# A change to a kernel

A Trainium2 kernel in Tile. Each change is traced through the code before it is run; then its result is given, and at the end why.

## The inputs

From the reference program:

~~~python
D_MODEL = 1024
BATCH = 1
SEQ = 512
DEPTH = 2
HEAD_DIM = 128
N_MEM_TOK = 256
MEM_HEADS = 4
MEM_W = MEM_HEADS * HEAD_DIM
A_GROUPS = ((128, 1), (512, 4), (2048, 16))
N_A_GROUPS = len(A_GROUPS)
A_HEADS = 8
A_W = A_HEADS * HEAD_DIM
B_Q_HEADS = 8
B_KV_HEADS = 2
B_GROUP = B_Q_HEADS // B_KV_HEADS
B_W = B_Q_HEADS * HEAD_DIM
B_KV_W = B_KV_HEADS * HEAD_DIM
MIX_W = A_W
BRANCH_W = MIX_W + MEM_W
IN_A = 3 * N_A_GROUPS * A_W + MEM_W + BRANCH_W
IN_B = B_W + 2 * B_KV_W + MEM_W + BRANCH_W
ROPE_THETA = 500000.0
ROT_DIM_A = HEAD_DIM // 4
AXIAL_THETA = 10000.0
GRID_W = 64
Q_BLOCK = 128
EPS = 1e-6
N_A = (DEPTH + 1) // 2
N_B = DEPTH // 2
kernel_name = 'hybrid_dilated_axial_gqa_encoder'
_drawn_inputs = setup_inputs
def setup_inputs(seed: int = 0) -> dict:
    key = jax.random.key(seed)
    ks = jax.random.split(key, 16)
    nrm = jax.random.normal
    f32 = jnp.float32
    return {
        'x': nrm(ks[0], (BATCH, SEQ, D_MODEL), f32),
        'mem': nrm(ks[1], (BATCH, N_MEM_TOK, D_MODEL), f32),
        'norm_g': 1.0 + 0.01 * nrm(ks[2], (DEPTH, D_MODEL), f32),
        'mem_norm_g': 1.0 + 0.01 * nrm(ks[3], (DEPTH, D_MODEL), f32),
        'w_mem_kv': nrm(ks[4], (DEPTH, D_MODEL, 2 * MEM_W), f32) * D_MODEL ** -0.5,
        'mem_qn_g': 1.0 + 0.01 * nrm(ks[5], (DEPTH, HEAD_DIM), f32),
        'mem_kn_g': 1.0 + 0.01 * nrm(ks[6], (DEPTH, HEAD_DIM), f32),
        'w_out': nrm(ks[7], (DEPTH, BRANCH_W, D_MODEL), f32) * BRANCH_W ** -0.5,
        'w_in_a': nrm(ks[8], (N_A, D_MODEL, IN_A), f32) * D_MODEL ** -0.5,
        'qn_a': 1.0 + 0.01 * nrm(ks[9], (N_A, N_A_GROUPS, HEAD_DIM), f32),
        'kn_a': 1.0 + 0.01 * nrm(ks[10], (N_A, N_A_GROUPS, HEAD_DIM), f32),
        'w_in_b': nrm(ks[11], (N_B, D_MODEL, IN_B), f32) * D_MODEL ** -0.5,
        'qn_b': 1.0 + 0.01 * nrm(ks[12], (N_B, HEAD_DIM), f32),
        'kn_b': 1.0 + 0.01 * nrm(ks[13], (N_B, HEAD_DIM), f32),
    }
def setup_inputs(seed=0):
    import zlib
    import numpy as np
    out = dict(_drawn_inputs(seed))
    spreads = {}
    factors = {'norm_g': 8.0,
     'mem_norm_g': 8.0,
     'mem_qn_g': 8.0,
     'mem_kn_g': 8.0,
     'qn_a': 8.0,
     'kn_a': 8.0,
     'qn_b': 8.0,
     'kn_b': 8.0}
    for name, (base, spread) in spreads.items():
        noise = np.random.default_rng([zlib.crc32(name.encode()), seed]).standard_normal(out[name].shape)
        drawn = base * np.exp(spread * noise) if base else spread * noise
        out[name] = __import__('jax').numpy.asarray(drawn.astype(out[name].dtype))
    for name, factor in factors.items():
        out[name] = (out[name] * factor).astype(out[name].dtype)
    return out
~~~

## The kernel

This version passes the check below. Parts that the changes do not touch are left out, as marked.

~~~python
import math
from contextlib import ExitStack
import numpy as np
import concourse.bass as bass
import concourse.tile as tile
from concourse import mybir
from concourse._compat import with_exitstack
F32 = mybir.dt.float32
F32R = mybir.dt.float32r
AF = mybir.ActivationFunctionType
ALU = mybir.AluOpType
AX = mybir.AxisListType
PSUM = bass.MemoryType.PSUM
DRAM = bass.MemoryType.DRAM
D, S, NM = 1024, 512, 256
EPS = 1e-6
# ... lines 17 to 32 left out
MEM_AT = 5
SET_AT = 22
MEM_B = 12
PREP_Y = 2
ACC_AT = 3
ROW_AT = 9
T2_V = ((2, 0),)
HOW = 'VVVV'
STAT_AT = 1
IDLE = (5, 1, 2)
KV = ((1, 2), (1, 1))
PREP_B = 1
# ... lines 45 to 51 stand in the diff
DIRECT = False
CHUNK_AT = 2
TAB_AT = 13
EN = 1
STEPS_X = 'N.0 N.1 N.2 11.0 11.1 N.3 12.0 N.4 12.1 L.0 U.0 L.1 U.1 S2.0 S2.1 S1.0 S1.1 S3.0 S3.1 S4.0 S4.1 22.0 22.1'
PD = (2, 1, 0, 1, 0, 2, 0, 0, 1, 1, 0, 1, 1, 0, 1, 0, 1, 2, 1, 1, 1, 1, 1)
X_AT = 1
STEPS_B = ('11.0 12.0', '11.1 12.1', 'L.0 U.0', 'L.1 U.1 S2.0 S2.1 S1.0 S1.1 S3.0 S3.1 S4.0 S4.1 22.0 22.1')
EO = ((1, 1), (2, 1), (1, 1), (1, 1, 0, 1, 0, 3, 0, 0, 0, 1, 3, 2))
YB = {'m': (4, 2), 'k': (1, 2, 1), 0: (1, 2, 1), 1: (1, 2, 3)}
Y = [3, 2, 2, 2, 3, 1, 3, 1, 2, 1]
A_ORDER = "01234567mab"
PLAN = ["T2"] * 2 + ["W2", "W1", "W2s"] + ["W2" if c.isdigit() else "W1" for c in A_ORDER[1:]] + ["W2"] + ["O1"] * 2 + ["T2b"] * 2 + ["W1b"] * 7 + ["W2b"] + ["O1"] * 2
T1_DMA = 14
KEEP = {'T2': 7, 'T2b': 4, 'O1': 8, 'W1': 7, 'W2': 8, 'W2s': 8, 'W1b': 8, 'W2b': 8, 'W2c': 8}
class Driver:
    def __init__(self):
# ... lines 69 to 71 left out
        self.after = []
        self.first = []
# ... lines 74 to 76 left out
    def free(self):
        due = [t for t in self.banks if t[0] <= self.slot + 1]
        self.banks = [t for t in self.banks if t[0] > self.slot + 1]
        for _, gen in due:
# ... lines 81 to 84 left out
    def spawn(self, gen, delay=0):
        self.urgent.append([self.slot + delay, gen])
    def later(self, gen, delay=0):
        self.bulk.append([self.slot + delay, gen])
    def late(self, f):
        self.after.append(f)
    def soon(self, f):
        self.first.append(f)
    def _begin(self):
        first, self.first = self.first, []
        for f in first:
# ... lines 96 to 114 left out
        self.after = []
# ... lines 116 to 122 left out
        self.after = []
    def drain(self):
        while self.urgent or self.bulk or self.first or self.banks:
# ... lines 126 to 128 left out
def trunk_kernel(ctx: ExitStack, tc: tile.TileContext, x, mem, wall, norm_g, mem_norm_g, gcol,
                 qn_a, kn_a, qn_b, kn_b, ident_d, mask_d, tab_a, tab_b, out):
    nc = tc.nc
    V, A, G, T = nc.vector, nc.scalar, nc.gpsimd, nc.tensor
    pool = ctx.enter_context(tc.tile_pool(name="pool", bufs=1))
    small = ctx.enter_context(tc.tile_pool(name="small", bufs=8))
    psum = ctx.enter_context(tc.tile_pool(name="psum", bufs=4, space=PSUM))
    dram = ctx.enter_context(tc.tile_pool(name="dram", bufs=4, space=DRAM))
    ctx.enter_context(tc.manual_schedule())
    drv = Driver()
    def big(dt=F32, name="big"):
        return pool.tile([128, 2048], dt, tag="big", name=name, bufs=NBIG)
    def m4(dt=F32, name="m4"):
        return pool.tile([128, 1024], dt, tag="m4", name=name, bufs=NM4)
    def s2(dt=F32, name="s2"):
        return pool.tile([128, 512], dt, tag="s2", name=name, bufs=NS2)
    def pj(name="pj"):
        return psum.tile([128, 512], F32, tag="pj", name=name, bufs=4)
    def at(name="at"):
        return psum.tile([128, 512], F32, tag="at", name=name, bufs=4)
    def sm(n, name):
        return small.tile([128, n], F32, tag="sm%d" % n, name=name)
    def split(hi, lo, src, mid=None):
        A.copy(hi, src)
        if mid:
            mid()
        V.tensor_tensor(lo, src, hi.bitcast(F32), ALU.subtract)
    def mm3(o, lh, ll, rh, rl, start, stop):
        T.matmul(o, lh, rh, start=start, stop=False, skip_group_check=True)
        T.matmul(o, lh, rl, start=False, stop=False, skip_group_check=True)
        T.matmul(o, ll, rh, start=False, stop=stop, skip_group_check=True)
# ... lines 160 to 165 stand in the diff
            self.users = {}
            first, d, g = {}, 0, 0
            for c in (2, 0, 1, *range(3, len(PLAN))):
                first[c] = d
                d += 4 if PLAN[c] in ("T2", "T2b", "W1", "W1b") else 2 if PLAN[c] == "O1" else 8
            assert d == wall.shape[0], (d, wall.shape)
            for c, kind in enumerate(PLAN):
                base, d = len(self.items), first[c]
                if kind in GROUPS:
                    units, nb = GROUPS[kind]
                    for u in range(units):
                        for x in (2 * u, 2 * u + 1):
                            self.items.append((c, "P", x))
# ... lines 179 to 184 left out
                else:
# ... lines 186 to 189 left out
                    for k in ORDER:
                        for x in range(n):
                            self.items.append((c, k, x))
                            self.last.append(g)
                            self.need.append(len(self.items))
                            if k[0] == "T":
# ... lines 196 to 201 left out
            self.free_at = self.last[self.items.index((PLAN.index("O1"), "P", 0))] - 3 + BIG_AT
# ... lines 203 to 213 left out
        def dma(self, most=9):
            while self.allocs and self.live < KEEP[self.allocs[0][2]] and most:
                key, d, kind = self.allocs[0]
                if kind == "T2b" and self.g < self.free_at:
                    break
                most -= 1
                self.allocs.pop(0)
                if kind == "T2b":
                    if key[2] % 2 == 0:
                        self.pair = big(name="wb")
                    self.tile[key] = self.pair[:, key[2] % 2 * 1024:key[2] % 2 * 1024 + 1024]
                    self.users[key] = 0
                else:
                    self.live += 1
                    self.tile[key] = m4(name="wl")
# ... lines 229 to 238 stand in the diff
            for n, (key, d) in enumerate(self.sums[:8]):
                if want and key != want:
                    continue
                c, k, x = key
                if k == "T1" and c >= T1_DMA:
                    if not self.ripe(self.load_at, key, force):
                        continue
                    G.dma_start(self.tile[key], wall[d], accum_op=ALU.add)
                elif k == "T1":
                    if not (self.ripe(self.load_at, key, force, FIRST_SUM if c == 2 else None) and self.ripe(self.at, (c, "11", x), force)):
                        continue
                    V.tensor_tensor(self.tile[key], self.tile[key], self.tile[c, "11", x], ALU.add)
                    self.use((c, "11", x))
                elif k == "T2":
# ... lines 253 to 259 left out
                elif k == "T3":
# ... lines 261 to 263 left out
                else:
                    if not (self.ripe(self.lo_at, (c, "21", x), force, 1) and self.ripe(self.at, (c, "T2", x), force)):
                        continue
                    self.tile[key] = self.tile[c, "21", x]
                    G.dma_start(self.tile[key], self.tile[c, "T2", x], accum_op=ALU.add)
                    self.use((c, "T2", x))
                self.at[key] = self.g
                self.sums.pop(n)
                return True
            return False
        def hi(self, force=False):
            i = self.n_hi
            if i >= len(self.items) or not self.ripe(self.at, self.items[i], force, 1 if self.items[i][1] == "T1" and self.items[i][0] < T1_DMA or self.items[i][1] == "T2" and self.items[i][::2] in T2_V else None):
                return False
            if i >= RING and self.last[i - RING] > self.g - (not force and self.items[i - RING][1] != "P"):
                return False
# ... lines 280 to 287 stand in the diff
        def lo(self):
            i = self.n_lo
# ... lines 290 to 297 stand in the diff
            while self.n_lo < n:
                if self.n_hi == self.n_lo:
                    key = self.items[self.n_hi]
                    if key not in self.at:
                        self.dma()
                    while key not in self.at:
                        assert self.sum(True, key) or self.sum(True), (self.g, key)
                    assert self.hi(True), (self.g, key)
                self.lo()
        def advance(self):
            self.g += 1
            self.low()
            self.sum()
            first = self.hi()
# ... lines 312 to 314 left out
            self.rest = first
        def low(self):
            if self.n_lo < self.n_hi and self.hi_at[self.n_lo] < self.g:
                self.lo()
        def catch_up(self):
            self.low()
            if self.rest:
                self.hi()
# ... lines 323 to 326 left out
    W = Weights()
    def chunk(units, nb, group, evac):
        ps = [None] * nb
        for u in range(units):
            w = []
            for h, l in (W.take(), W.take()):
                w += [(h[:, k * 512:(k + 1) * 512], l[:, k * 512:(k + 1) * 512]) for k in range(2)]
            for b in range(nb):
# ... lines 335 to 338 left out
                W.advance()
# ... lines 340 to 342 left out
                W.catch_up()
    n_half = [0]
    PRODUCTS = (("11", 1, True), ("12", 0, True), ("S2", 1, False), ("S1", 0, True), ("S3", 1, False), ("S4", 0, False), ("22", 1, False))
    def s_chunk(n, act, ev, tokens=True, pre=None, half=False, direct=False):
        units, per = n // 256, 1024 // n
        bank, snap = [None, None], {}
        def keep(name, u, b):
            t = snap[name, u] = s2(name="sn")
            A.copy(t, b)
            yield 1
        def add(q, name, u, b):
            t = snap[name, u]
            if q == "22":
                V.tensor_tensor(t, t, b, ALU.subtract)
            else:
                V.tensor_tensor(t, b, t, ALU.subtract if q == "12" else ALU.add)
            yield 1
            yield from ev(q, u, t)
        def last(u, b):
            if not direct:
                t = s2(name="sn")
                A.copy(t, b)
# ... lines 365 to 367 left out
        after = ((keep, "m1"), (add, "11", "m1"), (keep, "u2"), (keep, "m5"), (add, "22", "m5"), (add, "12", "u2"), (last,))
        for i, (a, s, fresh) in enumerate(PRODUCTS):
            while a not in act:
                drv.tick()
            if fresh:
                bank[s] = [pj() for _ in range(units)]
            for x in range(units):
                wh, wo = [t.rearrange("p (k c) -> p k c", c=n) for t in W.take()]
                ah, al = act[a][:, 0], act[a][:, 1]
                for b in range(2):
# ... lines 378 to 384 left out
                    bs = slice(b * 128, (b + 1) * 128)
                    for k in range(per):
                        kk = x * per + k
                        st, sp = fresh and kk == 0 and (units == 2 or b == 0), kk == 3
                        if tokens:
                            mm3(o, ah[:, kk, bs], al[:, kk, bs], wh[:, k], wo[:, k], st, sp)
                        else:
                            mm3(o, wh[:, k, bs], wo[:, k, bs], ah[:, kk], al[:, kk], st, sp)
                drv.free()
                W.advance()
# ... lines 395 to 400 left out
                W.catch_up()
    def rstd_of(ss, n, eps=EPS):
        r = sm(n, "rstd")
        e = sm(n, "mse")
        G.tensor_scalar(e, ss, eps, None, ALU.add)
# ... lines 406 to 410 left out
    tabs = pool.tile([128, 2048], F32, tag="tabs", name="tabs", bufs=1)
# ... lines 412 to 422 left out
        for _ in range(n):
            T.matmul(p, idle[:, 0:128], idle, start=True, stop=True)
    A.activation(small.tile([128, 1], F32, tag="sm1", name="warm"), half[:, 0:1], AF.Exp)
# ... lines 426 to 431 left out
    def norm_1(xb):
        ss = sm(1, "ss")
        A.activation(m4(name="sq"), xb.whole, AF.Square, scale=1.0 / 32.0, accum_out=ss)
        return rstd_of(ss, 1)
    def norm_2(xb, r, row, js=(0, 1)):
        for j in js:
            V.scalar_tensor_tensor(xb[j], xb[j], r, row[j], ALU.mult, ALU.mult)
    def turned(t):
        return t.rearrange("p (k t) -> p k t", k=4)
    def turn4(src):
        p = at("xT")
        for k in range(4):
            T.transpose(p[:, k * 128:(k + 1) * 128], src[:, k * 128:(k + 1) * 128], ident)
        return p.rearrange("p (k t) -> p k t", k=4)
    def nat(b):
        return lambda act, p, k: act.part[p][k][:, b * 128:(b + 1) * 128]
    NAT = [nat(b) for b in range(4)]
    def proj_t(act, sels, evac, pre=None):
        def group(w, u, b, p):
            for x in range(2):
                if pre:
                    pre(u, b, x)
                if pre and u == b == 0:
                    for a, o in ((0, 0), (1, 0), (0, 1)):
                        for k in (2 * x, 2 * x + 1):
                            T.matmul(p, sels[b](act, a, k), w[k][o], start=(k == a == o == 0), stop=False, skip_group_check=True)
# ... lines 458 to 462 left out
    part = {}
    def put_h(H, k, c, src, full=None):
        if c == 0:
            part[k] = big(F32R, "h" + k).rearrange("p (a k t) -> p a k t", a=2, k=4)
        cs = slice(c * 128, (c + 1) * 128)
        hi, lo = part[k][:, 0, :, cs], part[k][:, 1, :, cs]
        def cast():
            A.copy(hi, src)
            if full is not None:
                A.copy(full, src)
        def rest():
            V.tensor_tensor(lo, src if full is None else full, hi.bitcast(F32), ALU.subtract)
            if c:
                H[k] = part[k]
        drv.late(cast)
        drv.soon(rest)
    def plan(H, xb, norm):
        tmp = {}
        def top(k, c):
            src = xb(c)[k == "12"]
            put_h(H, k, c, turn4(src), turned(src))
        def low(c):
            p = [turn4(t) for t in xb(2 + c)]
            drv.late(lambda: [A.copy(turned(t), q) for t, q in zip(xb(2 + c), p)])
        def sums(c):
            tmp["S1", c], tmp["S2", c] = s2(name="xs1"), s2(name="xs2")
            for t, a, b in ((tmp["S1", c], xb(2 + c)[0], xb(2 + c)[1]), (tmp["S2", c], tmp["S1", c], xb(c)[0])):
                V.tensor_tensor(t, a, b, ALU.subtract)
        def put(k, c):
            x, y = xb(c), xb(2 + c)
            if k == "S3":
                V.tensor_tensor(y[0], x[0], y[0], ALU.subtract)
                t = y[0]
            elif k == "S4":
# ... lines 497 to 500 left out
            put_h(H, k, c, turned(t))
        def do(op):
# ... lines 503 to 506 left out
            elif f == "L":
                low(c)
            elif f == "U":
                sums(c)
            elif f in ("11", "12"):
# ... lines 512 to 521 left out
    def head_sq(p, n=4, eps=EPS, out=None):
        ss = sm(n, "hss")
        for j in range(n):
            jk = small.tile([128, 128], F32, tag="junk", name="junk", bufs=2)
            A.activation(jk, p[:, j * 128:(j + 1) * 128], AF.Square, scale=QS, accum_out=ss[:, j:j + 1])
        if out is None:
            return rstd_of(ss, n, eps)
        e = sm(n, "mse")
        G.tensor_scalar(e, ss, eps, None, ALU.add)
        G.tensor_tensor(out, pairs(e), pairs(half[:, 0:n]), ALU.pow)
# ... lines 532 to 535 left out
    def head_mul(p, r, n=4, dst=None):
        xn = (s2(name="xn") if dst is None else dst).rearrange("p (a b) -> p a b", a=4)
        V.tensor_tensor(xn[:, 0:n], p.rearrange("p (a b) -> p a b", a=4)[:, 0:n],
                        r[:, 0:n, None].to_broadcast([128, n, 128]), ALU.mult)
        return xn
    def transpose4(xn, n=4):
        p = at("qT")
        for j in range(n):
            T.transpose(p[:, j * 128:(j + 1) * 128], xn[:, j, :], ident)
        return p.rearrange("p (a b) -> p a b", a=4)
    gq_m = [gc[:, 6 + i:7 + i] for i in range(2)]
    gk_m = [gc[:, 8 + i:9 + i] for i in range(2)]
    class halves(list):
        def __init__(self, t):
            super().__init__((t[:, 0:512], t[:, 512:1024]))
            self.whole = t
    def row_load(name, src):
        t = m4(name="row")
# ... lines 554 to 616 stand in the diff
        yield 1
    def mem_kv(layer, M, pre=None):
# ... lines 619 to 625 stand in the diff
            q = transpose4(xn)
# ... lines 627 to 633 stand in the diff
        proj_t(M, NAT[:2], ev_k, pre)
        proj_t(M, NAT[:2], ev_v)
        return kt_, vt_
    def pipeline(n, *stages, ready=None, step=1):
        last = max(k for k, _, _ in stages)
        for t in range(n + last):
            while ready and t < n and not ready(t):
                yield 1
            for k, f, late in stages:
                if 0 <= t - k < n:
                    if late:
                        drv.late(lambda f=f, i=t - k: f(i))
# ... lines 646 to 648 left out
    def mem_attn(qm, km, vm, put, step, rq):
        sc, pr, pts, tp, oo = {}, {}, {}, {}, {}
        def score(i):
            h, b2 = divmod(i, 2)
            sp = sc[i] = at("sm").rearrange("p (b k) -> p b k", b=2)
            for j in range(2):
                cs = slice((2 * b2 + j) * 128, (2 * b2 + j + 1) * 128)
                mm3(sp[:, j, :], qm[h // 2][0][:, h % 2, cs], qm[h // 2][1][:, h % 2, cs], km[0][:, h, :], km[1][:, h, :], True, True)
        def top(i):
            pr[i] = (sm(2, "nmm"), sm(2, "denm"), s2(name="pm").rearrange("p (b k) -> p b k", b=2))
            h, b2 = divmod(i, 2)
            V.tensor_reduce(pr[i][0], sc[i], axis=AX.X, op=ALU.max, negate=True)
            G.tensor_tensor(pr[i][0], pr[i][0], rq[:, 2 * b2:2 * b2 + 2, h], ALU.mult)
        def exps(i):
# ... lines 663 to 665 left out
            for j in range(2):
                A.activation(pp[:, j], sp[:, j], AF.Exp, bias=nm[:, j:j + 1], scale=rq[:, 2 * b2 + j, h:h + 1], accum_out=den[:, j:j + 1])
        def recip(i):
            V.reciprocal(pr[i][1], pr[i][1])
        def scale(i):
            _, rd, pp = pr[i]
            for j in range(2):
                A.activation(pp[:, j], pp[:, j], AF.Copy, scale=rd[:, j:j + 1])
        def turn(i):
            pp = pr.pop(i)[2]
            pt2 = m4(F32R, "pmT").rearrange("p (a k q) -> p a k q", a=2, k=2)
            pts[i] = [pt2[:, 0], pt2[:, 1]]
            pt = tp[i] = at("pmt").rearrange("p (k q) -> p k q", k=2)
            for k in range(2):
                for j in range(2):
                    T.transpose(pt[:, k, j * 128:(j + 1) * 128], pp[:, j, k * 128:(k + 1) * 128], ident)
        def hi(i):
            A.copy(pts[i][0], tp[i])
        def lo(i):
            V.tensor_tensor(pts[i][1], tp.pop(i), pts[i][0].bitcast(F32), ALU.subtract)
        def pv(i):
# ... lines 687 to 690 left out
            for k in range(2):
                hs = slice(h * 128, (h + 1) * 128)
                mm3(oo[h][:, b2 * 256:b2 * 256 + 256], vm[0][:, k, hs], vm[1][:, k, hs], p[0][:, k], p[1][:, k],
                    k == 0, k == 1)
        def out_(i):
            h, b2 = divmod(i, 2)
            if b2:
                os = put(h)
                A.copy(os, oo.pop(h))
                put(h, os)
        e, r, c, t, v = PB["mem"]
        yield from pipeline(8, (0, score, 0), (v, pv, 0), (t, turn, 0), (r, recip, 0), (c, scale, 0), (e, exps, 0),
                            (0, top, 1), (t, hi, 1), (t, lo, 1), (v, out_, 1), step=step)
    def out_rest(ys, acc, done, evac):
        for n in range(2):
            def group(w, u, b, p):
                cs = slice(b * 128, (b + 1) * 128)
                while any(y is None for y in ys):
                    drv.tick()
                for k in range(4):
                    mm3(p, ys[k][0][:, cs], ys[k][1][:, cs], w[k][0], w[k][1], k == 0, k == 3)
# ... lines 712 to 718 left out
    def gates(od, o_done):
        ys, yf, y_done, YW = [None] * 4, [None, None], set(), {}
        def gate(H, first, g, half=False):
            yt = [[m4(F32R, "y").rearrange("p (h t) -> p h t", h=2) for _ in range(2)] for _ in range(2)] if g == 2 else None
            if g < 2:
                yf[g] = [m4(name="yf") for _ in range(2)]
            def ev(q, u, t):
                i, j = int(q[0]) - 1, int(q[1]) - 1
                h0, ts = first + 2 * j, slice(i * 256, (i + 1) * 256)
                def load():
                    o = s2(name="og")
# ... lines 730 to 732 left out
                th = s2(name="th")
                A.activation(th, t, AF.Tanh, scale=0.5)
                yield 1
                V.scalar_tensor_tensor(th, th, 1.0, t, ALU.add, ALU.mult)
# ... lines 737 to 743 left out
                elif g == 2 and OG_AT > 1:
                    yield OG_AT - 1
                if g < 2:
                    V.tensor_tensor(yf[g][j][:, i * 512:(i + 1) * 512], t, o, ALU.mult)
                    y_done.add((g, i, j))
                    return
                V.tensor_tensor(t, t, o, ALU.mult)
                yield 1
                tv = t.rearrange("p (h t) -> p h t", h=2)
                A.copy(yt[j][0][:, :, ts], tv)
# ... lines 754 to 760 left out
        def prep_y():
# ... lines 762 to 764 left out
            def put(k, src):
                t = big(F32R, "y" + k)
                hi, lo = [[t[:, a * 1024 + j * 512:a * 1024 + (j + 1) * 512] for j in range(2)] for a in range(2)]
                def cast():
                    for j in range(2):
                        A.copy(hi[j], src[j])
                def rest():
                    for j in range(2):
                        V.tensor_tensor(lo[j], src[j], hi[j].bitcast(F32), ALU.subtract)
                    YW[k] = t.rearrange("p (a k t) -> p a k t", a=2, k=4)
                drv.late(cast)
                drv.soon(rest)
            def less(o, a, b):
                for j in range(2):
                    V.tensor_tensor(o[j], a[j], b[j], ALU.subtract)
# ... lines 780 to 789 left out
            s1 = [s2(name="ys") for _ in range(2)]
            s2_ = [s2(name="ys") for _ in range(2)]
# ... lines 792 to 807 left out
    def out_proj(YW, ys, src, evac, tiles, half=False):
        acc, done = {}, set()
        def load():
            for i in range(2):
                for u, t in enumerate(tiles()):
                    nc.sync.dma_start(t, src[2 * i + u])
                    acc[2 * i + u] = halves(t)
# ... lines 815 to 821 left out
        drv.spawn(load(), ACC_AT)
# ... lines 823 to 827 left out
    mb = [halves(m4(name="m")) for _ in range(2)]
    def mem_load(b, j):
        nc.sync.dma_start(mb[b][j], mem[b * 128:(b + 1) * 128, j * 512:(j + 1) * 512])
    mem_load(0, 0)
    W.dma(1)
    mem_load(1, 0)
    W.dma(1)
    mem_load(0, 1)
    W.dma(1)
    mem_load(1, 1)
    W.dma(1)
    row_load("x0", norm_g[0:1, :])
    xt = [m4(name="x") for _ in range(4)]
    for c, n in enumerate(XW):
# ... lines 842 to 844 left out
        W.dma(n)
    tabA = s2(name="tabA")[:, 0:256].rearrange("p (b c d) -> p b c d", b=2, c=4)
    grA = s2(name="grA")[:, 0:192].rearrange("p (s c) -> p s c", s=6)
    def tables():
# ... lines 849 to 851 left out
        nc.sync.dma_start(grA[:, 0:3], qn_a[0:1, :, 0:32].to_broadcast([128, 3, 32]))
        nc.sync.dma_start(grA[:, 3:6], kn_a[0:1, :, 0:32].to_broadcast([128, 3, 32]))
        yield 1
    H, H2 = {}, {}
    xb = [halves(t) for t in xt]
# ... lines 857 to 865 left out
    def setup():
        V.tensor_tensor(gk, gc[:, 0:3], gc[:, 3:6], ALU.mult)
        V.tensor_scalar(gk, gk, QS, None, ALU.mult)
        V.tensor_scalar(gc[:, 6:8], gc[:, 6:8], QS, None, ALU.mult)
        V.memset(gk[0:32, :], 1.0)
        V.tensor_scalar(grA[:, 0:3], grA[:, 0:3], QS, None, ALU.mult)
        yield 1
        for cs_ in range(2):
            G.tensor_tensor(ropeA[:, cs_], tabA[:, cs_, :, None, :].to_broadcast([128, 4, 6, 32]),
                            grA[:, None].to_broadcast([128, 4, 6, 32]), ALU.mult)
            yield 1
    M = Act(NM)
# ... lines 878 to 901 stand in the diff
    drv.spawn(tables(), TAB_AT)
    drv.spawn(setup(), SET_AT)
    v0d = dram.tile([S, D], F32, name="v0d", bufs=1)
    v0w = v0d.rearrange("(p c) d -> c p d", c=4)
    def ev_v0(q, u, t):
# ... lines 907 to 912 stand in the diff
    o_done = set()
    def put_od(i, t=None):
        if t is None:
            return s2(name="o")
        nc.sync.dma_start(od[i], t)
        o_done.add(i)
    qm = [[m4(F32R, "qm").rearrange("p (h t) -> p h t", h=2) for _ in range(2)] for _ in range(2)]
    seen = [0]
    def ev_qm(q, u, t):
        i, j = int(q[0]) - 1, int(q[1]) - 1
        head_sq(t, out=rq_m[:, 2 * i:2 * i + 2, 2 * j:2 * j + 2])
        p = at("qT")
        for n in range(4):
            T.transpose(p[:, n * 128:(n + 1) * 128], t[:, (n % 2 * 2 + n // 2) * 128:(n % 2 * 2 + n // 2 + 1) * 128], ident)
        p = p.rearrange("p (h t) -> p h t", h=2)
        hi, lo = [v[:, :, i * 256:(i + 1) * 256] for v in qm[j]]
        yield from put_norm(p, gq_m[0], hi, lo)
# ... lines 930 to 934 left out
        yield from mem_attn(qm, km, vm, lambda h, t=None: put_od(8 + h, t), MEM_STEP[0], rq_m)
    drv.later(mem_a())
    def head_chunk(h):
        qk0 = m4(name="qk0").rearrange("p (a t) -> p a t", a=2)
        qs = m4(name="qs").rearrange("p (a t) -> p a t", a=2)
        ks = m4(name="ks").rearrange("p (a t) -> p a t", a=2)
        v12 = m4(name="v12").rearrange("p (b a e) -> p b a e", b=4, a=2)
        n_done = [0]
        def ev(q, u, t):
# ... lines 944 to 946 left out
            r = head_sq(t, n)
            if j:
                A.copy(v12[:, b], t[:, 256:512].rearrange("p (a e) -> p a e", a=2))
            yield Y[0]
            xn = head_mul(t, r, n, dst=t)
            ta = small.tile([128, 4, 32], F32, tag="ta", name="ta", bufs=2)
            tb_ = small.tile([128, 4, 32], F32, tag="tb", name="tb", bufs=2)
            G.tensor_tensor(ta[:, 0:n], xn[:, 0:n, 0:32], ropeA[:, 0, b, s0:s0 + n], ALU.mult)
            G.tensor_tensor(tb_[:, 0:n], xn[:, 0:n, 0:32], ropeA[:, 1, b, s0:s0 + n], ALU.mult)
            yield Y[1]
            V.tensor_tensor(xn[:, 0:n, 0:16], ta[:, 0:n, 0:16], tb_[:, 0:n, 16:32], ALU.subtract)
# ... lines 958 to 960 left out
            cs = slice(b * 128, (b + 1) * 128)
            def put():
                if j:
                    A.activation(ks[:, 0, cs], p[:, 0], AF.Copy, scale=gk[:, 1:2])
                    V.tensor_scalar(ks[:, 1, cs], p[:, 1], gk[:, 2:3], None, ALU.mult)
                else:
                    A.copy(qs[:, :, cs], p[:, 1:3])
                    A.copy(qk0[:, 0].rearrange("p (a c) -> p c a", c=4)[:, b], p[:, 0])
                    V.tensor_scalar(qk0[:, 1].rearrange("p (a c) -> p c a", c=4)[:, b], p[:, 3], gk[:, 0:1], None, ALU.mult)
                n_done[0] += 1
            drv.late(put)
# ... lines 972 to 974 left out
    def attn_a(h, qk0, qs, ks, v12, n_done):
        while n_done[0] < 8:
            yield 1
        st = small.tile([128, 2, 2, 4], F32, tag="st", name="st", bufs=2)
        prob = [m4(name="p").rearrange("p (b k) -> p b k", b=4) for _ in range(2)]
        todo = []
        def exps():
            for o, b, c0, c1 in todo:
                A.activation(prob[o][:, b, c0:c1], prob[o][:, b, c0:c1], AF.Exp, bias=st[:, o, 0, b:b + 1],
                             scale=-1.0, accum_out=st[:, o, 1, b:b + 1])
# ... lines 985 to 987 left out
        for o in range(2):
            new = []
            for b2 in range(2):
                sp = at("sa").rearrange("p (b k) -> p b k", b=2)
                mine = []
                for i in range(2):
                    b = 2 * b2 + i
                    cs = slice(b * 128, (b + 1) * 128)
                    if o == 0:
                        lo, hi = max(0, 128 * b - 64), min(S, 128 * b + 192)
                        c0 = lo - (128 * b - 64)
                        c1 = c0 + hi - lo
                        T.matmul(sp[:, i, c0:c1], qk0[:, 0, cs], qk0[:, 1, lo:hi], start=True, stop=True, skip_group_check=True)
                    else:
                        c0, c1 = 0, 256
                        for gg in range(2):
                            T.matmul(sp[:, i, gg * 128:(gg + 1) * 128], qs[:, gg, cs], ks[:, gg, cs],
# ... lines 1005 to 1010 left out
                drv.late(top)
# ... lines 1012 to 1018 left out
        def load_v0():
            v0 = s2(name="v0").rearrange("p (b e) -> p b e", b=4)
            hs = slice(h * 128, (h + 1) * 128)
# ... lines 1022 to 1025 left out
        ds = dram.tile([2, 128, 4, 2], F32, name="ds")
        stp = small.tile([128, 2, 4, 2], F32, tag="stp", name="stp", bufs=2)
        oth = small.tile([128, 2, 4, 2], F32, tag="oth", name="oth", bufs=2)
# ... lines 1029 to 1040 left out
        d = small.tile([128, 2, 8], F32, tag="d", name="d", bufs=2)
        V.tensor_tensor(d[:, 0], nm, own[:, :, 0], ALU.subtract)
        V.tensor_tensor(d[:, 1], nm, oth_[:, :, 0], ALU.subtract)
        e = small.tile([128, 2, 8], F32, tag="e", name="e", bufs=2)
        if EXP_AT:
            yield EXP_AT
        A.activation(e, d, AF.Exp)
        v0 = load_v0()
        yield Y[5]
        w = small.tile([128, 2, 8], F32, tag="w", name="w", bufs=2)
        V.tensor_tensor(w[:, 0], e[:, 0], own[:, :, 1], ALU.mult)
        V.tensor_tensor(w[:, 1], e[:, 1], oth_[:, :, 1], ALU.mult)
# ... lines 1053 to 1056 left out
        c = small.tile([128, 2, 4], F32, tag="c", name="c", bufs=2)
        V.scalar_tensor_tensor(c.rearrange("p o b -> p (o b)"), e[:, 0], 0.5, rd, ALU.mult, ALU.mult)
# ... lines 1059 to 1061 left out
        def scale(o):
            for b in range(4):
                c0, c1 = (64 if o == 0 and b == 0 else 0), (192 if o == 0 and b == 3 else 256)
                if SCALE_A:
                    A.activation(prob[o][:, b, c0:c1], prob[o][:, b, c0:c1], AF.Copy, scale=c[:, o, b:b + 1])
                else:
                    V.tensor_scalar(prob[o][:, b, c0:c1], prob[o][:, b, c0:c1], c[:, o, b:b + 1], None, ALU.mult)
        def turn(o):
            if o:
                parts = [[(b, k) for b in range(4)] for k in range(2)]
                pts[o] = m4(name="pT").rearrange("p (k t) -> p k t", k=2)
            else:
                parts = [[(0, 0), (3, 1), (0, 1), (1, 0)], [(1, 1), (2, 0), (2, 1), (3, 0)]]
                pts[o] = [m4(F32R, "pT") for _ in range(2)]
            for i, part in enumerate(parts):
                pt = at("pt")
                for n, (b, k) in enumerate(part):
                    T.transpose(pt[:, n * 128:(n + 1) * 128], prob[o][:, b, k * 128:(k + 1) * 128], ident)
                def copy(pt=pt, i=i):
                    if o:
                        (V.tensor_copy if i else A.copy)(pts[o][:, i], pt)
                    else:
                        js = slice(i * 512, (i + 1) * 512)
                        split(pts[0][0][:, js], pts[0][1][:, js], pt)
                drv.late(copy)
        def split_v0():
            v = [s2(F32R, "v0").rearrange("p (b e) -> p b e", b=4) for _ in range(2)]
            split(v[0], v[1], v0)
            return v
        def pv(o):
            oo = at("oo")
            if o:
                for b in range(4):
                    cs = slice(b * 128, (b + 1) * 128)
                    for k in range(2):
                        T.matmul(oo[:, cs], v12[:, b, k], pts[o][:, k, cs], start=(k == 0), stop=(k == 1), skip_group_check=True)
            else:
                vh, vl = v0s
                for m in range(4):
                    ms = slice(m * 256, (m + 1) * 256)
                    q = oo[:, (m - 1) * 128:(m + 1) * 128] if m else oo.rearrange("p (b t) -> p b t", b=4)[:, 0:4:3]
                    mm3(q, vh[:, m], vl[:, m], pts[0][0][:, ms], pts[0][1][:, ms], m == 0, m == 3)
            def comb():
                if o:
                    A.copy(rs, oo)
# ... lines 1107 to 1109 left out
            drv.late(comb)
        scale(1)
        yield Y[6]
        scale(0)
# ... lines 1114 to 1124 left out
    for c in A_ORDER:
        if c.isdigit():
            drv.later(attn_a(int(c), *head_chunk(int(c))))
        else:
            if c == "b":
                drv.spawn(prep_y(), PREP_Y)
            gate(H, *{"m": (8, 0), "a": (0, 1), "b": (4, 2)}[c])
    x1d = dram.tile([4, 128, D], F32, name="x1d", bufs=1)
    def row_x1():
        row_load("x1", norm_g[1:2, :])
        yield 1
    drv.spawn(row_x1(), ROW_AT)
    x1b = {}
    prep_b = plan(H2, lambda b: x1b[b], None)
    def ev_o(n, b, x1):
        if n:
            for j in range(2):
                nc.sync.dma_start(x1d[b][:, j * 512:(j + 1) * 512], x1[j])
            r = norm_1(x1)
            yield EN
            norm_2(x1, r, rows["x1"])
# ... lines 1146 to 1152 stand in the diff
    nc.sync.dma_start(tb_raw, tab_b.rearrange("p (c b e) -> p c b e", c=2, b=4))
    grB = s2(name="grB")[:, 0:256].rearrange("p (a e) -> p a e", a=2)
    nc.sync.dma_start(grB[:, 0], qn_b.to_broadcast([128, 128]))
    nc.sync.dma_start(grB[:, 1], kn_b.to_broadcast([128, 128]))
    def setup_b():
        V.tensor_scalar(grB[:, 0], grB[:, 0], QS, None, ALU.mult)
        yield 1
        for qk in (1, 0):
            for cs_ in range(2):
                for b in range(4):
                    V.tensor_tensor(ropeB[:, qk, cs_, b].rearrange("p (h e) -> p h e", h=2),
                                    tb_raw[:, cs_, b:b + 1, :].to_broadcast([128, 2, 64]),
                                    grB[:, qk].rearrange("p (h e) -> p h e", h=2), ALU.mult)
                yield SET_STEP
    drv.spawn(setup_b(), SET_B)
    od_b = dram.tile([12, 128, S], F32, name="odb", bufs=1)
    o_done_b = set()
    def put_ob(i, t=None):
        if t is None:
            return s2(name="o")
        nc.sync.dma_start(od_b[i], t)
        o_done_b.add(i)
    def turn_h(t):
        p = at("qT")
        for n in range(4):
            m = n % 2 * 2 + n // 2
            T.transpose(p[:, n * 128:(n + 1) * 128], t[:, m * 128:(m + 1) * 128], ident)
        return p.rearrange("p (h t) -> p h t", h=2)
    km, vm = mem_kv(1, Ms[1])
    qm_b = [[m4(F32R, "qm").rearrange("p (h t) -> p h t", h=2) for _ in range(2)] for _ in range(2)]
    seen_b = [0]
    def ev_qmb(q, u, t):
        i, j = int(q[0]) - 1, int(q[1]) - 1
        head_sq(t, out=rq_m[:, 2 * i:2 * i + 2, 2 * j:2 * j + 2])
        p = turn_h(t)
        hi, lo = [v[:, :, i * 256:(i + 1) * 256] for v in qm_b[j]]
        yield from put_norm(p, gq_m[1], hi, lo)
# ... lines 1190 to 1194 left out
        yield from mem_attn(qm_b, km, vm, lambda h, t=None: put_ob(8 + h, t), MEM_STEP[1], rq_m)
    drv.later(mem_b())
    def rope_b(t, qk, i, d):
        def v(x):
            return x.rearrange("p (b h e) -> p b h e", b=2, h=2)
        ta, sb = s2(name="ta"), s2(name="sb")
        V.tensor_tensor(v(ta), v(t), ropeB[:, qk, 0, 2 * i:2 * i + 2, None, :].to_broadcast([128, 2, 2, 128]), ALU.mult)
        V.tensor_tensor(v(sb), v(t), ropeB[:, qk, 1, 2 * i:2 * i + 2, None, :].to_broadcast([128, 2, 2, 128]), ALU.mult)
        yield d[1]
        x, ta, sb = [y.rearrange("p (a e) -> p a e", a=4) for y in (t, ta, sb)]
        V.tensor_tensor(x[:, :, 0:64], ta[:, :, 0:64], sb[:, :, 64:128], ALU.subtract)
        V.tensor_tensor(x[:, :, 64:128], ta[:, :, 64:128], sb[:, :, 0:64], ALU.add)
        yield d[2]
    def ev_rot(t, qk, i, hi, lo, d):
        r = head_sq(t)
# ... lines 1210 to 1213 left out
        drv.late(lambda: A.copy(hi, p))
        drv.soon(lambda: V.tensor_tensor(lo, p, hi.bitcast(F32), ALU.subtract))
        yield 1
    kbT = [m4(F32R, "kbT").rearrange("p (h t) -> p h t", h=2) for _ in range(2)]
    vb = [m4(F32R, "vb").rearrange("p (b e) -> p b e", b=4) for _ in range(2)]
    n_rot = [0]
    def ev_kv(q, u, t):
        i, j = int(q[0]) - 1, int(q[1]) - 1
        if j:
            hi, lo = [v[:, 2 * i:2 * i + 2] for v in vb]
            tv = t.rearrange("p (b e) -> p b e", b=2)
            A.activation(hi, tv, AF.Copy, scale=0.5)
            yield 1
            V.scalar_tensor_tensor(lo, tv, 0.5, hi.bitcast(F32), ALU.mult, ALU.subtract)
# ... lines 1228 to 1232 left out
    def attn_b():
        sc, pr, pts, tp, rs, oo = {}, {}, {}, {}, {}, {}
        def score(i):
            h, b = divmod(i, 4)
            qh, ql = qs_b[h // 4]
            cs = slice(b * 128, (b + 1) * 128)
            sc[i] = at("sb")
            mm3(sc[i], qh[h % 4 // 2][:, h % 2, cs], ql[h % 4 // 2][:, h % 2, cs], kbT[0][:, h // 4], kbT[1][:, h // 4], True, True)
        def top(i):
            pr[i] = sm(1, "nmb"), sm(1, "denb"), s2(name="pb")
            V.tensor_reduce(pr[i][0], sc[i], axis=AX.X, op=ALU.max, negate=True)
        def exps(i):
            nm, den, pp = pr[i]
            A.activation(pp, sc.pop(i), AF.Exp, bias=nm, accum_out=den)
        def recip(i):
            V.reciprocal(pr[i][1], pr[i][1])
        def scale(i):
            _, rd, pp = pr[i]
            A.activation(pp, pp, AF.Copy, scale=rd)
        def turn(i):
            b2, j = divmod(i, 2)
            pp = pr.pop(i)[2]
            if j == 0:
                pts[b2] = [m4(F32R, "pbT").rearrange("p (k q) -> p k q", k=4) for _ in range(2)]
            tp[i] = at("ptb").rearrange("p (k q) -> p k q", k=4)
            for k in range(4):
                T.transpose(tp[i][:, k, :], pp[:, k * 128:(k + 1) * 128], ident)
        def hi(i):
            b2, j = divmod(i, 2)
            A.copy(pts[b2][0][:, :, j * 128:(j + 1) * 128], tp[i])
        def lo(i):
            b2, j = divmod(i, 2)
            qs = slice(j * 128, (j + 1) * 128)
            V.tensor_tensor(pts[b2][1][:, :, qs], tp.pop(i), pts[b2][0][:, :, qs].bitcast(F32), ALU.subtract)
        def pv(i):
            h, b = divmod(i, 4)
            if b % 2:
                pT = pts.pop(i // 2)
                o = oo[i] = at("ob")[:, 0:256]
                es = slice(h // 4 * 128, h // 4 * 128 + 128)
# ... lines 1273 to 1364 left out
    return np.eye(128, dtype=np.float32), mask, tab_a, tab_b
# ... lines 1366 to 1391 left out
~~~

## The check

Each version is built for the chip and then run in the instruction-level simulator with its race detector on. The run must end, and the outputs must be finite and agree with the reference within bounds. A version can fail by a data race, a semaphore race, a deadlock, NaN or inf, wrong values, a read of memory that it has not written, or a refusal by the build. The simulator fills memory that was never written with NaN and refuses most reads of bytes that still belong to an earlier tile. Tile gives a tile its slot at its first write; tiles of one tag take their slots in the order in which the code first writes them, while other ready work may be reordered; a deadlock over slots is found when the kernel is built.

## Change 1, to the kernel above

~~~diff
--- before.py
+++ after.py
@@ -45,7 +45,9 @@
 HALF = {'a': 2, 'b': 3, 'o': 0}
 SET_B = 14
 MEM_STEP = (1, 1)
-MEM_D = 4
+MEM_D = 1
+MEM_S = 2
+STORE_AT = 8
 SET_STEP = 3
 SCALE_A = True
 PB = {'mem': (1, 2, 3, 4, 5), 'b': (1, 2, 3, 4, 5)}
@@ -160,6 +162,7 @@
     ORDER = ("11", "21", "T2", "T1", "T3", "22", "T4")
     LOADS = (("11", "11"), ("21", "21"), ("T1", "12"), ("T2", "22"), ("T3", "12"), ("22", "22"))
     GROUPS = {"T2": (2, 2), "T2b": (2, 2), "O1": (1, 4)}
+    HALVES = (slice(0, 512), slice(512, 1024))
     class Weights:
         def __init__(self):
             self.items, self.last, self.need, self.allocs, self.sums = [], [], [], [], []
@@ -229,10 +232,11 @@
                 self.load_at[key] = self.g
                 if key[1][0] != "T":
                     self.at[key] = self.g
-                for cs in self.parts(len(self.tile) == 1):
+                for cs in HALVES if len(self.tile) == 1 else [slice(0, 1024)]:
                     nc.sync.dma_start(self.tile[key][:, cs], wall[d][:, cs])
-        def parts(self, first):
-            return [slice(0, 512), slice(512, 1024)] if first else [slice(0, 1024)]
+        def gains(self, key):
+            c = 2 * key[2] + (8 if PLAN[key[0]] == "T2b" else 0)
+            return [(HALVES[k], mg[:, c + k:c + k + 1]) for k in range(2)]
         def ripe(self, at, key, force, n=None):
             return key in at and (force or self.g - at[key] >= (LEAD if n is None else n))
         def sum(self, force=False, want=None):
@@ -280,8 +284,12 @@
             self.n_hi += 1
             wh = pool.tile([128, 1024], F32R, tag="wh", name="wh", bufs=RING)
             wo = pool.tile([128, 1024], F32R, tag="wo", name="wo", bufs=RING)
-            for cs in self.parts(i == 0):
-                A.copy(wh[:, cs], self.tile[self.items[i]][:, cs])
+            key = self.items[i]
+            if PLAN[key[0]][0:2] == "T2":
+                for cs, g in self.gains(key):
+                    A.activation(wh[:, cs], self.tile[key][:, cs], AF.Copy, scale=g)
+            else:
+                A.copy(wh, self.tile[key])
             self.hi_at.append(self.g)
             self.op.append((wh, wo))
             return True
@@ -290,8 +298,11 @@
             self.n_lo += 1
             wh, wo = self.op[i]
             key = self.items[i]
-            for cs in self.parts(i == 0):
-                V.tensor_tensor(wo[:, cs], self.tile[key][:, cs], wh[:, cs].bitcast(F32), ALU.subtract)
+            if PLAN[key[0]][0:2] == "T2":
+                for cs, g in self.gains(key):
+                    V.scalar_tensor_tensor(wo[:, cs], self.tile[key][:, cs], g, wh[:, cs].bitcast(F32), ALU.mult, ALU.subtract)
+            else:
+                V.tensor_tensor(wo, self.tile[key], wh.bitcast(F32), ALU.subtract)
             self.lo_at[key] = self.g
             self.use(key)
         def ready(self, n):
@@ -554,63 +565,40 @@
         nc.sync.dma_start(t, src.to_broadcast([128, D]))
         rows[name] = halves(t)
     Ms = {}
-    mstat = pool.tile([128, 2, 4, 2], F32, name="mstat")
+    mstat = pool.tile([128, 4, 2], F32, name="mstat")
     mgr = pool.tile([16, 128], F32, name="mgr")
     mg = pool.tile([128, 16], F32, name="mg")
+    mtd = dram.tile([2, 2, 128, 1024], F32R, name="mtd", bufs=1)
     def mem_gain():
         p = at("mgT")
         T.transpose(p[:, 0:16], mgr, ident[0:16, 0:16])
         V.tensor_copy(mg, p[:, 0:16])
-    def mem_stat(layer, b, t):
-        ss, e, r, f = [mstat[:, layer, i] for i in range(4)]
+    def mem_stat(b, t):
+        ss, e, r, f = [mstat[:, i] for i in range(4)]
         A.activation(m4(name="sq"), t.whole, AF.Square, scale=1.0 / 32.0, accum_out=ss[:, b:b + 1])
         if b:
             G.tensor_scalar(e, ss, 4.0, 4.0 * EPS, ALU.mult, ALU.add)
             G.tensor_scalar(f, e, 0.25 * EPS, None, ALU.mult)
             G.tensor_tensor(r, e, half[:, 0:2], ALU.pow)
-    def mem_turn(M, layer, t, b, j, how="A", mid=None):
+    def mem_turn(M, t, b, j, how="V", mid=None):
         p = turn4(t[j])
-        c = 8 * layer + 4 * j
-        hi, lo = [[M.part[a][4 * j + k][:, b * 128:(b + 1) * 128] for k in range(4)] for a in range(2)]
-        hi4, lo4 = [M.tiles[a][j][:, :, b * 128:(b + 1) * 128] for a in range(2)]
-        gb = mg[:, c:c + 4, None].to_broadcast([128, 4, 128])
-        u = turned(s2(name="mt")) if how == "T" else None
-        def cast():
-            if how == "V":
-                V.tensor_tensor(hi4, p, gb, ALU.mult)
-            elif how == "T":
-                V.tensor_tensor(u, p, gb, ALU.mult)
-                A.copy(hi4, u)
-            else:
-                for k in range(4):
-                    A.activation(hi[k], p[:, k], AF.Copy, scale=mg[:, c + k:c + k + 1])
-        def rest():
-            if how == "T":
-                V.tensor_tensor(lo4, u, hi4.bitcast(F32), ALU.subtract)
-                return
-            for k in range(4):
-                V.scalar_tensor_tensor(lo[k], p[:, k], mg[:, c + k:c + k + 1], hi[k].bitcast(F32), ALU.mult, ALU.subtract)
-        if layer == 0:
-            cast()
-            if mid:
-                mid()
-            rest()
-        else:
-            drv.late(cast)
-            drv.soon(rest)
-    def mem_norm(layer):
-        t = [m4(name="m") for _ in range(2)]
-        for b in range(2):
-            nc.sync.dma_start(t[b], mem[b * 128:(b + 1) * 128])
-        t = [halves(v) for v in t]
-        yield MEM_D
+        hi, lo = [M.tiles[a][j][:, :, b * 128:(b + 1) * 128] for a in range(2)]
+        (V.tensor_copy if how == "V" else A.copy)(hi, p)
+        if mid:
+            mid()
+        V.tensor_tensor(lo, p, hi.bitcast(F32), ALU.subtract)
+    def mem_store(M):
+        for a in range(2):
+            for j in range(2):
+                nc.sync.dma_start(mtd[a, j].rearrange("p (k t) -> p k t", k=4), M.tiles[a][j])
+                yield MEM_S
+    def mem_again():
         M = Act(NM)
-        for b in range(2):
-            mem_stat(layer, b, t[b])
-            for j in range(2):
-                mem_turn(M, layer, t[b], b, j)
-                yield 1
-        Ms[layer] = M
+        for j in range(2):
+            for a in range(2):
+                nc.sync.dma_start(M.tiles[a][j], mtd[a, j].rearrange("p (k t) -> p k t", k=4))
+            yield MEM_D
+        Ms[1] = M
     def put_norm(q, gain, hi, lo):
         drv.late(lambda: A.activation(hi, q, AF.Copy, scale=gain))
         drv.soon(lambda: V.scalar_tensor_tensor(lo, q, gain, hi.bitcast(F32), ALU.mult, ALU.subtract))
@@ -619,7 +607,7 @@
         kt_ = [m4(F32R, "kmT").rearrange("p (h t) -> p h t", h=4) for _ in range(2)]
         vt_ = [m4(F32R, "vm").rearrange("p (b e) -> p b e", b=2) for _ in range(2)]
         def ev_k(b, p):
-            r = head_sq(p, eps=mstat[:, layer, 3, b:b + 1])
+            r = head_sq(p, eps=mstat[:, 3, b:b + 1])
             yield KV[layer][0]
             xn = head_mul(p, r)
             yield KV[layer][1]
@@ -627,7 +615,7 @@
             cs = slice(b * 128, (b + 1) * 128)
             yield from put_norm(q, gk_m[layer], kt_[0][:, :, cs], kt_[1][:, :, cs])
         def ev_v(b, p):
-            r = mstat[:, layer, 2, b:b + 1]
+            r = mstat[:, 2, b:b + 1]
             A.activation(vt_[0][:, b], p, AF.Copy, scale=r)
             V.scalar_tensor_tensor(vt_[1][:, b], p, r, vt_[0][:, b].bitcast(F32), ALU.mult, ALU.subtract)
             yield 1
@@ -878,24 +866,24 @@
     warm_up(IDLE[0])
     mem_gain()
     warm_up(IDLE[1])
-    mem_turn(M, 0, mb[0], 0, 0, HOW[0], lambda: W.hi(True))
+    mem_turn(M, mb[0], 0, 0, HOW[0], lambda: W.hi(True))
     warm_up(IDLE[2])
     W.lo()
     W.hi(True)
     W.lo()
     def pre(u, b, x):
         if (u, b, x) == (0, 0, 1):
-            mem_turn(M, 0, mb[1], 1, 0, HOW[1])
+            mem_turn(M, mb[1], 1, 0, HOW[1])
             W.hi(True)
             W.lo()
             W.hi(True)
         if (u, b, x) == (0, 1, 1):
-            mem_turn(M, 0, mb[0], 0, 1, HOW[2])
+            mem_turn(M, mb[0], 0, 1, HOW[2])
         if (u, b, x) == (1, 0, 0):
-            mem_turn(M, 0, mb[1], 1, 1, HOW[3])
+            mem_turn(M, mb[1], 1, 1, HOW[3])
     def stats():
         for b in range(2):
-            mem_stat(0, b, mb[b])
+            mem_stat(b, mb[b])
             yield 1
     drv.spawn(stats(), STAT_AT)
     drv.spawn(prep(STEPS_X, PD), X_AT)
@@ -907,6 +895,7 @@
         i, j = int(q[0]) - 1, int(q[1]) - 1
         nc.sync.dma_start(v0w[2 * i + u][:, j * 512:(j + 1) * 512], t)
         yield 1
+    drv.spawn(mem_store(M), STORE_AT)
     km, vm = mem_kv(0, M, pre)
     s_chunk(512, H, ev_v0)
     od = dram.tile([12, 128, S], F32, name="od", bufs=1)
@@ -1146,7 +1135,7 @@
             x1b[b] = x1
             yield 1
             yield from prep_b(STEPS_B[b], EO[b])
-    drv.spawn(mem_norm(1), MEM_B)
+    drv.spawn(mem_again(), MEM_B)
     out_proj(YW, ys, xv, ev_o, lambda: [m4(name="acc") for _ in range(2)])
     ropeB = pool.tile([128, 2048], F32, tag="tabs", name="tabs", bufs=1).rearrange("p (a c b e) -> p a c b e", a=2, c=2, b=4)
     tb_raw = s2(name="tbraw").rearrange("p (c b e) -> p c b e", c=2, b=4)
~~~

### Trace

1. The hunks in order.
- Constants: `MEM_D` becomes 1; `MEM_S = 2` and `STORE_AT = 8` are new.
- `HALVES` is added beside `GROUPS`; `parts` goes and `gains` comes, which indexes `mg`.
- `dma` splits the first load by `HALVES`.
- `hi` and `lo` of `Weights` apply a gain where `PLAN[key[0]][0:2] == "T2"`, writing `wh` and `wo`.
- `mstat` loses its layer axis; `mtd`, a DRAM tile `[2, 2, 128, 1024]` of F32R, is added.
- `mem_turn` writes plain transposes to `M.tiles`; `mem_norm` is replaced by `mem_store` and `mem_again`.
- `ev_k` and `ev_v` index the smaller `mstat`; the call sites follow.
- `mem_store(M)` is spawned before `mem_kv(0, M, pre)`; `mem_again()` replaces `mem_norm(1)`.

2. Do the gains meet the right channels? `GROUPS["T2"]` is `(2, 2)`, so x runs 0 to 3, and `chunk` cuts each taken tile in two halves of 512 columns. Item x = 0 holds contraction tiles 0 and 1, x = 2 holds 4 and 5, x = 3 holds 6 and 7. `c = 2 * key[2]` gives columns 0, 4 and 6, with `c + k` for the second half. T2b adds 8, giving columns 8 to 15. The old code used `8 * layer + 4 * j + k`, which is the same numbering over eight tiles. The contraction index is the partition of both operands, so scaling weight rows equals scaling the transposed memory.

3. Is `mg` written before `W.hi` reads it? `mem_gain()` ends with `V.tensor_copy(mg, p[:, 0:16])`. The first printed `W.hi(True)` is in the lambda passed to the first `mem_turn`, which comes after `mem_gain()`. The four `W.dma(1)` calls touch only weight tiles. The name `mg` is a local of the kernel function and is bound before `hi` runs. `HALVES` is a local of the same function, not of the class, so the methods resolve it. Both close on those lines.

4. Are the gain instructions legal? `A.activation(wh[:, cs], ..., AF.Copy, scale=g)` takes a `[128, 1]` SBUF scale, and the ScalarE page allows a per-partition pointer. In `lo`, the tile, `g` and `wh` are all 128 partitions starting at 0, so the Vector quadrant hazard for two SBUF inputs does not arise. The low part is product minus high part, so the split still sums to the gained weight.

5. Do the shared statistics hold? `mem_stat` sums the squares of raw memory, which no layer gain enters. `ss, e, r, f` take indices 0 to 3; `ev_k` reads 3 and `ev_v` reads 2, matching the old meaning. Layer 1 reads the same values, since memory is the same for both layers. The old layer-1 computation was redundant.

6. Does `mem_turn` finish before the store? Writes to M are (b, j) = (0, 0) before `mem_kv`, then (1, 0) at `(0, 0, 1)`, (0, 1) at `(0, 1, 1)` and (1, 1) at `(1, 0, 0)`. The store is delayed by 8 slots. The left-out lines of `chunk` hold the tick; with one slot per (unit, bank) the last write falls in the third slot, before slot 8. Shape: `mtd[a, j]` is `[128, 1024]`, viewed as `[128, 4, 256]`; `M.tiles[a][j]` is sliced `[:, :, b * 128:...]` for b = 0, 1, giving 256 tokens by 4 tiles. The shapes agree.

7. What does each new DMA do with its dtype? The store is `nc.sync.dma_start(mtd[a, j].rearrange(...), M.tiles[a][j])`. Its destination was declared `dram.tile([2, 2, 128, 1024], F32R, ...)`. The Trainium skill's page "DMA: Bandwidth & Descriptors" says a float32r source is read as float32, so a float32r destination always counts as a cast. It also says a cast during DMA is reserved to SWDGE, issued from GpSimd, and that this is enforced at build time. Here the issuer is `nc.sync`, which is HWDGE. Equal dtypes on the two sides do not escape: source F32R is taken as float32, destination stays float32r, so the two differ.

8. Do the views drop the F32R type? `rearrange` reshapes only, and no `.bitcast(F32)` stands on either side in `mem_store`. In `mem_again`, the destination is `M.tiles[a][j]` and the source `mtd`. The `Act` class is left out, but `hi.bitcast(F32)` in `mem_turn` implies its tiles are F32R, so the load meets the same rule. The store needs no such inference, since `mtd` is printed as F32R.

9. Does another printed DMA load or store F32R from `nc.sync`? The weight loads go to tiles made by `m4(name="wl")` and `big(name="wb")`, with default F32. `mem_load`, `row_load`, `put_od`, `x1d` and `v0w` move default-F32 tiles to or from F32 memory or kernel arguments. No printed precedent contradicts step 7.

10. Remaining places. M's four `m4` slots now live until the four stores issued from slot 8 in steps of 2, longer than before; `NM4` is in left-out lines, so the slot total cannot be formed. The reload is far later than the store, and `mtd` is a Tile DRAM tile, whose read after write Tile tracks. `mem_again` fills all four tiles before `Ms[1] = M`. These produce no separate finding.

11. Weighing. The arithmetic of moving the gain closes in steps 2 to 5 and the order closes in step 6. The slot lifetime is only a possibility. The float32r destination on the sync queue is met on every schedule, when the first `mem_store` instruction is built, before any simulation. Forecast: the build refuses the kernel over the casting DMA.

Verdict before the run: the build refuses it (chance of passing: 12 in 100).

### Result

The version was refused by the build.

~~~text
ValueError: only gpsimd can initiate dmas that cast (dtypes that differ, or float32r to float32r), but attempted to cast in_=AP(tensor=Tile(name='act_122', shape=VecI64([128, 1024]), dtype=dt.float32r, base_partition=0, manual_sbuf_range=None, manual_base_name=None, donated_from=None), offset=0, ap=[[1024, 128], [256, 4], [1, 256]], const_val=None, runtime_checks=(), dep_tracking_offset=None) to out=AP(tensor=Tile(name='mtd_86', shape=VecI64([2, 2, 128, 1024]), dtype=dt.float32r, base_partition=0, manual_sbuf_range=None, manual_base_name=None, donated_from=None), offset=0, ap=[[1024, 128], [256, 4], [1, 256]], const_val=None, runtime_checks=(), dep_tracking_offset=None)
  line 353, in chunk: drv.tick()
  line 109, in tick: self._step(self.urgent, t)
  line 101, in _step: t[0] = self.slot + max(1, next(t[1]))
  line 593, in mem_store: nc.sync.dma_start(mtd[a, j].rearrange("p (k t) -> p k t", k=4), M.tiles[a][j])
~~~

## Trying a fix

Step 7 found this fault. The message names the `mem_store` line: `in_` is `act_122` and `out` is `mtd_86`, both float32r, issued from `nc.sync`. Step 8's load in `mem_again` pairs the same dtypes, so the patch issues both lines from `G`, keeping the operand tiles F32R.

~~~diff
--- before.py
+++ after.py
@@ -591,5 +591,5 @@
         for a in range(2):
             for j in range(2):
-                nc.sync.dma_start(mtd[a, j].rearrange("p (k t) -> p k t", k=4), M.tiles[a][j])
+                G.dma_start(mtd[a, j].rearrange("p (k t) -> p k t", k=4), M.tiles[a][j])
                 yield MEM_S
     def mem_again():
@@ -597,5 +597,5 @@
         for j in range(2):
             for a in range(2):
-                nc.sync.dma_start(M.tiles[a][j], mtd[a, j].rearrange("p (k t) -> p k t", k=4))
+                G.dma_start(M.tiles[a][j], mtd[a, j].rearrange("p (k t) -> p k t", k=4))
             yield MEM_D
         Ms[1] = M
~~~

Both casting copies now start on the engine that the message allows. The values were already written as F32R, so a second conversion should leave them unchanged, and the reloaded tiles still have a float32r writer. The risks are the longer life of the four memory tiles among the `NM4` slots, whose count is not printed, and more work in the Pool queue beside the accumulating weight loads. Neither shows a definite fault, so passing is more likely than not. Chance of passing: 77 in 100.

The patched version passed the check.

The run confirms that both directions build and pass once `G` issues them; the patched version was not run on a chip. The patch cures the fault for the check: the transfers stay, issued from the engine that may cast. Neither hunk was tested alone. The patch gives up issue from the sync queue, so descriptor generation for eight transfers falls to GpSimd, beside the accumulating weight loads and the small `G` operations.

## Why change 1 failed

The rule is in the message and in the Trainium skill's page "DMA: Bandwidth & Descriptors": a float32r source is read as float32, so a float32r destination always casts, and a cast belongs to a DMA issued from GpSimd. Before the change the memory was loaded a second time into `m4(name="m")` tiles, float32 by default, and the engines wrote the float32r tiles, so no `nc.sync` transfer here had a float32r side.

On a chip. The build refuses this version, so no program exists and nothing reaches a chip.

The trace in hindsight. The forecast of a refusal was right. Steps 7 and 8 decided it; the inference in step 8 that the `Act` tiles are F32R, made with `Act` left out, is borne out by the message.

Step 6 rested on the left-out lines of `chunk` for its slot count, and step 10 left the slots of tag `m4` open because `NM4` is not printed. The patched version keeps the gain arithmetic, the slots at which the stores are issued and the longer life of M's tiles, and it passes, so those doubts are settled for the check.

To carry over. When a change adds a DMA, check the issuing engine and both dtypes. With a float32r source read as float32, a DMA whose dtypes differ is a cast, so a float32r destination counts as one even from a float32r source, and only GpSimd may issue it.
